# A change to a kernel

A Trainium2 kernel in raw Bass. Each change is traced through the code before it is run; then its result is given, and at the end why.

## The inputs

From the reference program:

~~~python
D_MODEL = 1024
BATCH = 1
SEQ = 256
DEPTH = 2
GRID_W = 64
CTX_LEN = 256
EPS = 1e-6
N_MOD = 9
FFN_HIDDEN = 2816
DA_HEADS = 4
DA_DH = 64
DA_DV = 2 * DA_DH
DA_WIDTH = DA_HEADS * DA_DV
Q_BLOCK = 128
ROPE_BASE = 10000.0
ROPE_PAIRS = DA_DH // 4
HY_WIDTH = 256
HY_ORDER = 2
HY_EMB = 33
HY_BANDS = (HY_EMB - 1) // 2
HY_FILTER_HIDDEN = 64
HY_FAST_DECAY = 0.3
HY_SLOW_DECAY = 1.5
HY_TARGET = 1e-2
SG_WIDTH = 256
SG_GROUPS = 4
SG_CHUNK = 128
N_BRANCH = 3
MIX_WIDTH = DA_WIDTH + HY_WIDTH + SG_WIDTH
HY_OFF = 3 * DA_WIDTH
SG_OFF = HY_OFF + (HY_ORDER + 1) * HY_WIDTH
IN_WIDTH = SG_OFF + 2 * SG_WIDTH
kernel_name = 'hybrid_diffattn_hyena_gmlp_macaron_dit'
_drawn_inputs = setup_inputs
def setup_inputs(seed: int = 0) -> dict:
    key = jax.random.key(seed)
    ks = iter(jax.random.split(key, 32))
    f32 = jnp.float32
    def nrm(shape, scale):
        return jax.random.normal(next(ks), shape, f32) * scale
    L = DEPTH
    return {
        'x': nrm((BATCH, SEQ, D_MODEL), 1.0),
        'c': nrm((BATCH, D_MODEL), 1.0),
        'ctx': nrm((BATCH, CTX_LEN, D_MODEL), 1.0),
        'c_ctx': nrm((D_MODEL,), 1.0),
        'ada_w': nrm((L, D_MODEL, N_MOD * D_MODEL), D_MODEL ** -0.5),
        'ada_b': nrm((L, N_MOD * D_MODEL), 0.02),
        'norm_g': 1.0 + nrm((L, 3, D_MODEL), 0.02),
        'ffn_up': nrm((L, 2, D_MODEL, 2 * FFN_HIDDEN), D_MODEL ** -0.5),
        'ffn_down': nrm((L, 2, FFN_HIDDEN, D_MODEL), FFN_HIDDEN ** -0.5),
        'w_in': nrm((L, D_MODEL, IN_WIDTH), D_MODEL ** -0.5),
        'da_qk_gain': 1.0 + nrm((L, 2, DA_DH), 0.02),
        'da_lambda': nrm((L, 4, DA_DH), 0.1),
        'da_subln': 1.0 + nrm((L, DA_DV), 0.02),
        'hy_conv_w': nrm((L, 3, (HY_ORDER + 1) * HY_WIDTH), 0.5),
        'hy_conv_b': nrm((L, (HY_ORDER + 1) * HY_WIDTH), 0.02),
        'hy_f_w1': nrm((L, HY_EMB, HY_FILTER_HIDDEN), HY_EMB ** -0.5),
        'hy_f_b1': nrm((L, HY_FILTER_HIDDEN), 0.1),
        'hy_f_w2': nrm((L, HY_FILTER_HIDDEN, HY_FILTER_HIDDEN), HY_FILTER_HIDDEN ** -0.5),
        'hy_f_b2': nrm((L, HY_FILTER_HIDDEN), 0.1),
        'hy_f_freq': 1.0 + nrm((L, HY_FILTER_HIDDEN), 0.05),
        'hy_f_w3': nrm((L, HY_FILTER_HIDDEN, 2 * HY_ORDER * HY_WIDTH), HY_FILTER_HIDDEN ** -0.5),
        'hy_skip': nrm((L, HY_ORDER, HY_WIDTH), 0.5),
        'sg_ln_g': 1.0 + nrm((L, SG_WIDTH), 0.02),
        'sg_ln_b': nrm((L, SG_WIDTH), 0.02),
        'sg_w': nrm((L, SG_GROUPS, SG_CHUNK, SG_CHUNK), SG_CHUNK ** -0.5),
        'sg_b': 1.0 + nrm((L, SG_GROUPS, SG_CHUNK), 0.02),
        'gate_w': nrm((L, D_MODEL, N_BRANCH * D_MODEL), D_MODEL ** -0.5),
        'gate_b': nrm((L, N_BRANCH * D_MODEL), 0.02),
        'w_br': nrm((L, MIX_WIDTH, D_MODEL), DA_WIDTH ** -0.5),
        'w_o': nrm((L, D_MODEL, D_MODEL), D_MODEL ** -0.5),
    }
def setup_inputs(seed=0):
    import zlib
    import numpy as np
    out = dict(_drawn_inputs(seed))
    spreads = {}
    factors = {'norm_g': 2.926,
     'da_qk_gain': 8.0,
     'da_subln': 30.92,
     'hy_conv_b': 8.0,
     'hy_f_b1': 4.54,
     'hy_f_b2': 3.886,
     'hy_f_freq': 8.0,
     'sg_ln_g': 8.0,
     'sg_ln_b': 8.0,
     'sg_b': 8.0,
     'gate_b': 8.0}
    for name, (base, spread) in spreads.items():
        noise = np.random.default_rng([zlib.crc32(name.encode()), seed]).standard_normal(out[name].shape)
        drawn = base * np.exp(spread * noise) if base else spread * noise
        out[name] = jnp.asarray(drawn.astype(out[name].dtype))
    for name, factor in factors.items():
        out[name] = (out[name] * factor).astype(out[name].dtype)
    return out
~~~

## The kernel

This version passes the check below. Parts that the changes do not touch are left out, as marked.

~~~python
from contextlib import ExitStack
import math
import numpy as np
import concourse.bass as bass
from concourse import mybir
F32 = mybir.dt.float32
F32R = mybir.dt.float32r
ACT = mybir.ActivationFunctionType
ALU = mybir.AluOpType
AX = mybir.AxisListType
P = 128
D = 1024
KD = D // P
SEQ = 256
TOK = 512
NT = TOK // P
DEPTH = 2
# ... lines 18 to 21 left out
HEADS, DH, DV = 4, 64, 128
DA = HEADS * DV
# ... lines 24 to 37 left out
COLS_A, COLS_B = 120, 32
def lam_init(layer):
    return 0.8 - 0.6 * math.exp(-0.3 * layer)
# ... lines 41 to 44 left out
class Chain:
    def __init__(self, eng, sem):
        self.eng, self.sem, self.n = eng, sem, 0
    def step(self, ins):
        self.n += 1
        return ins.then_inc(self.sem, 1)
    def after(self, back=0):
        self.eng.wait_ge(self.sem, self.n - back)
# ... lines 53 to 56 left out
    for branch, gate, row, pairs in (("c", 2, DA + HYW, 1), ("b", 1, DA, 1), ("a", 0, 0, 2)):
# ... lines 58 to 76 left out
    at = 2
# ... lines 78 to 93 left out
    at = 6
    for step in hyena:
# ... lines 96 to 108 left out
def build(nc, t, out):
    ctx = ExitStack()
    with ctx:
        place_at = [16640]
        def sb(name, shape, dt=F32, at=None):
            size = -(-math.prod(shape[1:]) * 4 // 32) * 32
            where = place_at[0] if at is None else at
            if at is None:
                place_at[0] += size
            assert where + size <= 229344, (name, where + size)
            return nc.alloc_sbuf_tensor_at(name, shape, dt, offset=where)
        def sem(name):
            return ctx.enter_context(nc.semaphore(name))
# ... lines 122 to 135 left out
        lam = sb("lam", [P, DEPTH])
# ... lines 137 to 147 left out
        sq_h = sb("sq_h", [P, KD, TOK], at=h_lo_at)
# ... lines 149 to 159 left out
        lsum = sb("lsum", [P, 2 * DEPTH])
# ... lines 161 to 193 left out
        gate = sb("gate", [P, 4, TOK])
        ws = sb("ws", [P, 4, P], at=gate_at)
        merged_at = place_at[0]
        merged = sb("merged", [P, KD, TOK])
        hy_at = place_at[0]
        hy = sb("hy", [P, 6, TOK])
# ... lines 200 to 205 stand in the diff
        yc_at = place_at[0]
        yc_hi = sb("yc_hi", [P, 2, TOK], F32R)
        sgm = sb("sgm", [P, 2, TOK], at=yc_at)
        sgv_at = place_at[0]
        sgv = sb("sgv", [P, NT, SGW])
        htok = sb("htok", [P, NT, HYW], at=sgv_at)
# ... lines 212 to 234 left out
        ps = ctx.enter_context(nc.psum_tensor("ps", [P, 8, 512], F32))
# ... lines 236 to 264 left out
        lam_v = sem("lam_v")
        lam_a = sem("lam_a")
# ... lines 267 to 286 left out
        def by_layer(name):
# ... lines 288 to 295 stand in the diff
        dft_loaded = sem("dft_loaded")
        conv_ready = by_layer("conv_ready")
        z_ready = by_layer("z_ready")
        qk_normed = by_layer("qk_normed")
        ln_done = by_layer("ln_done")
        ws_ready = sem("ws_ready")
        qkT_ready = by_layer("qkT_ready")
        yc_full = by_layer("yc_full")
# ... lines 304 to 308 left out
        ya_hi_ready = by_layer("ya_hi_ready")
        ya_ready = by_layer("ya_ready")
        htok_ready = by_layer("htok_ready")
        hprod_ready = by_layer("hprod_ready")
        max_ready = by_layer("max_ready")
        exp_ready = by_layer("exp_ready")
        a_ready = by_layer("a_ready")
# ... lines 316 to 321 stand in the diff
        out_turned = sem("out_turned")
# ... lines 323 to 327 left out
        for layer in range(DEPTH):
# ... lines 329 to 335 left out
        FFNS = [(0, 0, TOK), (0, 2, TOK), (1, 0, TOK), (1, 2, SEQ)]
        MIX_T = [TOK, SEQ]
# ... lines 338 to 357 left out
        def _(sp):
            sp.dma_start(ident[:, :], t["ident"]).then_inc(const_loaded, 16)
            for c in range(NT):
                src = (t["x"][0] if c < 2 else t["ctx"][0])[(c % 2) * P:(c % 2 + 1) * P, :]
# ... lines 362 to 378 left out
            def load_ffn(f):
# ... lines 380 to 382 left out
                if f == 0:
                    sp.wait_ge(x0_ready, 2 * NT)
# ... lines 385 to 415 left out
        SCHED = [mix_schedule(T // SEQ) for T in MIX_T]
        SMALL = [small_products(s) for s in SCHED]
        UNITS = [softmax_units(T // SEQ) for T in MIX_T]
        GEMM_AT = {g[0]: n for n, g in enumerate(mix_gemms(0))}
        N_CHUNKS = [T // P for T in MIX_T]
# ... lines 421 to 438 left out
        def power_request(layer, what):
            return sum(len(p) for p in POWERS[:layer]) + POWERS[layer].index(what)
# ... lines 441 to 451 left out
        def _(pool):
# ... lines 453 to 471 left out
            def power(request, cols, first=0):
                pool.wait_ge(ms_ready, request + 1)
                pool.tensor_tensor(rstd[:, first:first + cols], ms[:, first:first + cols], half_pow[:, 0:cols], ALU.pow)\
                    .then_inc(rstd_ready, 1)
# ... lines 476 to 482 left out
            def load_filter(layer):
                if layer == 0:
                    pool.wait_ge(mod_step, ADA_START)
                    pool.wait_ge(lam_v, 2 * DEPTH)
# ... lines 487 to 501 left out
            def load_ada(f):
# ... lines 503 to 509 left out
                for a, b in runs:
                    w_ada, col = t["ada_w"][a // ADA_GROUPS], (a % ADA_GROUPS) * 512
                    v0 = 4 * (a - ADA_START)
                    def unit(i, j, wait):
                        if wait is not None:
                            pool.wait_ge(ada_step, wait)
                        src = w_ada[2 * j * P:(2 * j + 2) * P, bass.ds(i * 512 + col, 512)]
                        pool.dma_start(ada_raw[:, j % 2, :].rearrange("p (k n) -> p k n", k=2),
                                       src.rearrange("(k p) n -> p k n", p=P)).then_inc(ada_loaded[j % 2], 16)
# ... lines 519 to 525 left out
            def load_mix_constants(layer):
# ... lines 527 to 534 left out
                               .partition_broadcast(P)).then_inc(n, 16)
                for g in range(4):
# ... lines 537 to 542 stand in the diff
                    for c in range(2):
                        pool.dma_start(dft[:, c, way, :, :], t["dft"][way, c * P:(c + 1) * P]).then_inc(dft_loaded, 16)
# ... lines 545 to 547 left out
            for layer in range(DEPTH):
                add_squares(3 * layer, TOK, sq_h)
                power(power_request(layer, "ffn_a"), NT)
# ... lines 551 to 554 left out
                add_squares(3 * layer + 1, TOK, sq_h)
                power(power_request(layer, "mix"), NT)
                load_mix_constants(layer)
# ... lines 558 to 567 stand in the diff
                power(power_request(layer, "ffn_b"), NT)
                if layer == 0:
# ... lines 570 to 572 left out
        def _(act):
            act.dma_start(crow[0:KD, :], t["c"].rearrange("a (k p) -> (a k) p", p=P)).then_inc(c_loaded, 16)
            act.dma_start(crow[KD:, :], t["c_ctx"].rearrange("(k p) -> k p", p=P)).then_inc(c_loaded, 16)
# ... lines 576 to 583 stand in the diff
                if step < 2:
                    act.activation(f_sin[:, step, :], f_arg[:, :], ACT.Sin).then_inc(flt_a, 1)
                elif step < 6:
                    c, way = (step - 2) // 2, step % 2
                    act.activation(tmag[:, c, way, :], taps[:, c, way, :], ACT.Abs).then_inc(flt_a, 1)
            def split_high(w, slot, cols=512, wait=None, free=None):
# ... lines 590 to 592 left out
                src = raw[:, slot, :].rearrange("p (k n) -> p k n", k=2)[:, :, 0:cols]
                dst = w_hi[:, slot, :].rearrange("p (k n) -> p k n", k=2)[:, :, 0:cols]
                act.activation(dst, src, ACT.Copy).then_inc(hi_ready, 1)
# ... lines 596 to 604 left out
            def copy_rows2(i):
                act.wait_ge(rows2_done, i + 1)
                act.activation(rows2[:, i, :], ps[0:2, 4 + i, :], ACT.Copy).then_inc(rows2_out, 1)
            def norm(n, T, squares):
                for k in range(KD):
                    if n == 0:
                        act.wait_ge(x0_ready, 2 * NT)
                    else:
# ... lines 613 to 618 stand in the diff
                        split_high(v, v % SLOTS, 512, 32 * (v // SLOTS + 2))
                    copy_rows2(2)
                for k in range(KD):
                    act.wait_ge(hf_step, HF_FULL(n, k))
                    act.activation(h_hi[:, k, 0:T], hf[:, k % 3, 0:T], ACT.Copy).then_inc(h_hi_ready, 1)
            def ffn(f):
                layer, sub, T = FFNS[f]
                w0 = ffn_first[f]
                def drain_up(g, parity):
# ... lines 628 to 633 left out
                    for i in range(2):
                        act.wait_ge(uf_ready, g * 2 + (KF * f + i + 1))
                        dst = u_hi[:, bass.ds(g * 2 + i, 1), 0:T] if not isinstance(g, int) else u_hi[:, 2 * g + i:2 * g + i + 1, 0:T]
                        act.activation(dst, uf[:, i:i + 1, 0:T], ACT.Copy).then_inc(u_hi_ready, 1)
# ... lines 638 to 657 left out
            def mix(layer):
                T, nc_, S = MIX_T[layer], N_CHUNKS[layer], MIX_T[layer] // SEQ
# ... lines 660 to 664 left out
                for name, _, _, _, pairs, _ in mix_gemms(layer)[:4]:
# ... lines 666 to 669 left out
                    for i in range(in_tiles(layer, name)):
                        if name in ("k", "q"):
                            col = DA if name == "k" else 0
                            tile_in(name, i)
                            act.activation(qk[:, i, col:col + DA], ps[:, bank0 + i, :], ACT.Copy)\
                                .then_inc(drained[layer][name], 1)
                        elif name == "v":
                            tile_in(name, i)
                            act.activation(vtok[:, i, :], ps[:, bank0 + i, :], ACT.Copy).then_inc(drained[layer][name], 1)
                        elif name == "sgv":
                            tile_in(name, i)
                            act.activation(sgv[:, i, :], ps[:, bank0 + i, 0:SGW], ACT.Gelu)\
                                .then_inc(drained[layer][name], 1)
                def drain_features(name):
                    for i in range(4):
# ... lines 685 to 694 stand in the diff
                    act.wait_ge(small_done[layer], small[step] + 1)
                    return ps[:, 4 + 2 * (small[step] % 2):6 + 2 * (small[step] % 2), :]
                def free(step):
                    return slot_free[layer][small[step] % 2]
                for step in SCHED[layer]:
                    kind = step[0]
                    if kind == "pair":
                        split_ahead(w)
                        w += 1
                    elif kind == "drain":
                        name = step[1]
                        if name[0] == "f":
                            drain_features(name)
                            if name == "f1":
                                for i in range(2):
                                    act.wait_ge(yc_full[layer], i + 1)
                                    act.activation(yc_hi[:, i, 0:T], sgu[:, i, 0:T], ACT.Copy)\
                                        .then_inc(yc_hi_ready[layer], 1)
                        elif name.startswith("gate_"):
                            branch, g = "abc".index(name[5]), int(name[6])
                            for i in range(4):
                                tile_in(name, i)
                                if name == "gate_c0":
# ... lines 718 to 724 stand in the diff
                                               bias=A[:, col:col + 1]).then_inc(drained[layer][name], 1)
                    elif kind == "qk_turn":
                        c, bank = step[1], small_in(step)
                        if c < nc_:
                            act.activation(qT[:, :, c * P:(c + 1) * P], bank[:, 0, :].rearrange("p (h n) -> p h n", h=HEADS),
                                           ACT.Copy)
                        act.activation(kT[:, :, c * P:(c + 1) * P], bank[:, 1, :].rearrange("p (h n) -> p h n", h=HEADS),
                                       ACT.Copy).then_inc(qkT_ready[layer], 1)
# ... lines 733 to 750 left out
                    elif kind == "turn":
# ... lines 752 to 754 left out
                        act.activation(aT[:, :], bank[:, 0, :], ACT.Copy).then_inc(aT_ready[layer], 1)
# ... lines 756 to 775 left out
                    elif kind == "h_inv" and step[1] == 1 and step[2] == S - 1:
                        act.wait_ge(yb_full, layer + 1)
                        act.activation(yb_hi[:, :, 0:T], hy[:, 0:2, 0:T], ACT.Copy).then_inc(yb_hi_ready, 1)
                    elif kind == "y_turn":
                        c, bank = step[1], small_in(step)
                        for i in range(2):
                            ins = act.activation(ya_hi[:, :, (2 * c + i) * P:(2 * c + i + 1) * P],
                                                 bank[:, i, :].rearrange("p (h n) -> p h n", h=HEADS),
                                                 ACT.Copy, scale=B[:, 28:29])
                        ins.then_inc(ya_hi_ready[layer], 1)
# ... lines 786 to 792 stand in the diff
                        split_ahead(w)
                        w += 1
            for layer in range(DEPTH):
                norm(3 * layer, TOK, sq_h)
                ffn(2 * layer)
                norm(3 * layer + 1, TOK, sq_h)
                mix(layer)
                norm(3 * layer + 2, MIX_T[layer], sq_m)
                ffn(2 * layer + 1)
        @block.tensor
        def _(pe):
# ... lines 804 to 824 left out
            def ada0_group(i, q):
                if i == 0:
                    pe.wait_ge(sil_ready, 1)
                pe.wait_ge(ada0_loaded[q], 16)
                for k in range(KD):
                    ins = pe.matmul(ps[0:2, 4 + i, :], sil_c[:, k, :], ada0[:, q, k * 512:(k + 1) * 512],
                                    start=k == 0, stop=k == KD - 1)
                ins.then_inc(rows2_done, 1)
# ... lines 833 to 843 left out
            def filter_step(layer, step):
# ... lines 845 to 865 left out
                else:
                    fc, part = (step - 7) // 2, (step - 7) % 2
# ... lines 868 to 872 left out
            def norm_sums(n, T, squares):
                nt = T // P
                if n > 0:
                    pe.wait_ge(x_ready, KD * (n - 1) + 4)
                    pe.wait_ge(ada_taken, sum(ADA_FFN_GROUPS[:(2 * n + 1) // 3]))
                else:
                    pe.wait_ge(prm_ready, 1)
                for k in (0, 4, 5, 6, 7):
                    if k == 0:
                        pe.wait_ge(squares_added, 3 * (n + 1))
                    else:
                        pe.wait_ge(squared, KD * n + k + 1)
                    for c in range(nt):
                        ins = pe.matmul(ps[:, MISC, c:c + 1], squares[:, k, c * P:(c + 1) * P], ones[:, 0:1],
                                        start=k == 0 and c == 0, stop=k == KD - 1, skip_group_check=True)
                ins.then_inc(sums_done, 1)
            def norm_spread(n, T):
# ... lines 890 to 902 stand in the diff
            fold_sums(4, acc0).then_inc(ada0_done, 1)
# ... lines 904 to 908 left out
            def feature_pair(w, offsets, banks, moving, k0, T, first, last, done, before=None, chunk=None):
# ... lines 910 to 926 left out
            def ffn(f):
# ... lines 928 to 937 left out
                def up_group(g, parity, w_at, fold_before):
# ... lines 939 to 944 left out
                    for j in range(4):
                        middle, after = filter_steps(f, g, j)
# ... lines 947 to 953 left out
                        ins = feature_pair(w_at + j, up_tiles(), banks, H, 2 * j, T, j == 0, j == 3, tile_done[f],
                                           before=first_pair if j == 0 else steps_in_middle,
# ... lines 956 to 970 left out
                for half in range(2):
# ... lines 972 to 977 left out
                    def down_pair(w, k0, w_value, u_value, first, last):
# ... lines 979 to 981 left out
                        ins = feature_pair(w, (0, P, 2 * P, 3 * P), banks, U, k0, T, first, last, tile_done[f],
                                           before=first_pair if first else None)
# ... lines 984 to 994 left out
            def mix(layer):
                T, nc_, S = MIX_T[layer], N_CHUNKS[layer], MIX_T[layer] // SEQ
# ... lines 997 to 1001 left out
                def token_pair(name, j, w):
# ... lines 1003 to 1005 left out
                    for i in range(tiles):
                        if j == 0 and GEMM_AT[name] >= 2:
                            before = mix_gemms(layer)[GEMM_AT[name] - 2][0]
                            if i < in_tiles(layer, before):
                                pe.wait_ge(drained[layer][before], i + 1)
# ... lines 1011 to 1019 left out
                def mix_pair(name, j, w, banks, moving, before, chunk=None):
                    last = j == gemms[name][4] - 1
                    feature_pair(w, (0, P, 2 * P, 3 * P), banks, moving, 2 * j, T, j == 0, last, done,
                                 before=before if j == 0 else None, chunk=chunk).then_inc(pair_used, 1)
# ... lines 1024 to 1028 left out
                def small_at(step):
                    n = small[step]
                    if n < 2:
                        pe.wait_ge(drained[layer]["sgv"], nc_)
                        pe.wait_ge(drained[layer]["q"], nc_)
# ... lines 1034 to 1037 left out
                for step in SCHED[layer]:
                    kind = step[0]
                    if kind == "pair":
                        name, j = step[1:]
# ... lines 1042 to 1051 stand in the diff
                            branch = name[3]
                            if j == 0:
                                pe.wait_ge({"a": ya_ready[layer], "b": yb_ready, "c": yc_ready[layer]}[branch],
                                           {"a": S, "b": layer + 1, "c": 2}[branch])
# ... lines 1056 to 1060 left out
                    if kind in ("drain", "heads"):
# ... lines 1062 to 1067 left out
                    elif kind == "qk_turn":
                        c = step[1]
                        pe.wait_ge(qk_normed[layer], NT + min(c + 1, nc_))
# ... lines 1071 to 1074 left out
                    elif kind == "sg_mix":
                        pe.wait_ge(ln_done[layer], nc_)
# ... lines 1077 to 1095 left out
                    elif kind == "mixv":
                        qcs, key0, h = units[step[1]]
                        pe.wait_ge(aT_ready[layer], step[1] + 1)
                        pe.wait_ge(drained[layer]["v"], 4)
# ... lines 1100 to 1102 left out
                                ins = pe.matmul(bank[:, 0, i * DV:(i + 1) * DV], aT[:, (i * n + k) * P:(i * n + k + 1) * P],
                                                vtok[:, key0 + k, h * DV:(h + 1) * DV], start=k == 0, stop=k == n - 1)
# ... lines 1105 to 1111 stand in the diff
                            for i in range(2):
                                ins = transpose(bank[:, c // 2, (c % 2) * HYW + i * P:(c % 2) * HYW + (i + 1) * P],
                                                hy[:, 2 * order + i, c * P:(c + 1) * P], P)
                    elif kind == "h_fwd":
# ... lines 1116 to 1118 left out
                        for part in range(2):
# ... lines 1120 to 1124 left out
                    elif kind == "h_inv":
                        _, order, s = step
                        pe.wait_ge(hprod_ready[layer], order * S + s + 1)
# ... lines 1128 to 1140 left out
                for g in range(2):
                    for j in range(4):
# ... lines 1143 to 1146 left out
                        def before(m):
                            if g == 1:
                                pe.wait_ge(drained[layer]["br_a1"], m + 1)
# ... lines 1150 to 1174 left out
        def _(dve):
            chain = Chain(dve, v_step)
            def link(ins):
                chain.step(ins)
                chain.after()
            dve.memset(ms[:, :], 1.0).then_inc(v_step, 1)
# ... lines 1181 to 1186 left out
            def take_parameters():
# ... lines 1188 to 1192 left out
                for layer in range(DEPTH):
                    col = prm[:, layer, COLS_A + 28:COLS_A + 29]
                    ins = dve.tensor_scalar(col, col, 1.0 - lam_init(layer), None, ALU.mult)
                    link(ins) if layer == 0 else ins.then_inc(prm_ready, 1)
                dve.wait_ge(prm_ready, 1)
            flat_mod = mod[:, :, :, :].rearrange("p l c s -> p (l c) s")
            def partial_sums(acc, src, k, sem, before, first):
                for s in range(2):
                    if first:
                        ins = dve.tensor_scalar(acc[:, s, :], src, sil_c[:, k, s:s + 1], None, ALU.mult)
                    else:
                        dve.wait_ge(sem, before + (s - 1))
# ... lines 1205 to 1207 left out
            def sum_group(q):
                dve.wait_ge(ada0_loaded[q], 16)
                dve.wait_ge(sil_ready, 1)
                for k in range(KD):
                    partial_sums(acc0, ada0[:, q, k * 512:(k + 1) * 512], k, acc0_step, 2 * k, k == 0)
            take_parameters()
            dve.wait_ge(lv_loaded, 16)
            for layer in range(DEPTH):
                pairs = lv[:, layer, :, :].rearrange("p (i j) n -> p i j n", j=2)
# ... lines 1217 to 1228 stand in the diff
            def filter_step(layer, step):
                v0, p0 = FLT_V * layer, FLT_P * layer
                Bc = prm[:, layer, COLS_A:]
# ... lines 1232 to 1252 left out
                else:
                    fc, part = (step - 7) // 2, (step - 7) % 2
# ... lines 1255 to 1270 left out
            def norm_scale(n, T, request):
                nt = T // P
                dve.wait_ge(sums_done, n + 1)
                dve.tensor_scalar(ms[:, 0:nt], ps[:, MISC, 0:nt], 1.0 / D, EPS, ALU.mult, ALU.add).then_inc(ms_ready, 1)
# ... lines 1275 to 1278 left out
            def norm_apply(n, T):
                S = T // SEQ
                layer, sub = n // 3, n % 3
                dve.wait_ge(rstd_spread, n + 1)
                def low(k):
                    dve.wait_ge(h_hi_ready, KD * n + k + 1)
                    dve.tensor_tensor(h_lo[:, k, 0:T], hf[:, k % 3, 0:T], h_hi[:, k, 0:T].bitcast(F32),
                                      ALU.subtract).then_inc(h_ready, 1)
                for k in range(KD):
# ... lines 1288 to 1290 left out
                    dve.wait_ge(hf_step, HF_FULL(n, k) - S)
                    for s in range(S):
                        part = hf[:, k % 3, s * SEQ:(s + 1) * SEQ]
# ... lines 1294 to 1307 left out
            def ffn(f):
                layer, sub, T = FFNS[f]
                w0, n, S = ffn_first[f], 3 * (f // 2) + 2 * (f % 2), FFNS[f][2] // SEQ
# ... lines 1311 to 1384 left out
            def residual(n, k, bank, S):
                for s in range(S):
                    part = x[:, k, s * SEQ:(s + 1) * SEQ]
# ... lines 1388 to 1390 left out
            def mix(layer):
                T, nc_, S = MIX_T[layer], N_CHUNKS[layer], MIX_T[layer] // SEQ
                w = mix_first[layer]
                small, units = SMALL[layer], UNITS[layer]
                Bc = prm[:, layer, COLS_A:]
                drain = drained[layer]
# ... lines 1397 to 1399 left out
                def head_squares(name, c):
                    is_k = name == "k"
                    dve.wait_ge(drain[name], c + 1)
                    chain.after()
                    src = qk[:, c, DA * is_k:DA * is_k + DA]
# ... lines 1405 to 1407 left out
                    dve.tensor_scalar(mean, mean, 1.0 / DH, EPS, ALU.mult, ALU.add).then_inc(ms_ready, 1)
                def head_norm(name, c):
# ... lines 1410 to 1412 left out
                    dve.wait_ge(rstd_ready, power_request(layer, f"{name}{c}") + 1)
                    part = qk[:, c, DA * is_k:DA * is_k + DA]
                    heads = part.rearrange("p (h n) -> p h n", n=DH)
# ... lines 1416 to 1436 left out
                    dve.tensor_tensor(x2, x2, t1, ALU.add).then_inc(qk_normed[layer], 1)
                    dve.wait_ge(qk_normed[layer], NT * (not is_k) + c + 1)
                def ln_stats(c):
                    if c == 0:
                        dve.wait_ge(drain["sgv"], nc_)
                    link(dve.bn_stats(stats[:, c, 0:6], sgv[:, c, :]))
                    chain.step(dve.bn_aggr(stats[:, c, 6:8], stats[:, c, 0:6]))
                    if c == nc_ - 1:
                        chain.after()
                        dve.tensor_scalar(ms[:, 0:nc_], stats[:, 0:nc_, 7], EPS, None, ALU.add).then_inc(ms_ready, 1)
                def ln_apply(c):
                    if c == 0:
                        dve.wait_ge(rstd_ready, power_request(layer, "ln") + 1)
                    part = sgv[:, c, :]
# ... lines 1451 to 1462 stand in the diff
                for c in range(nc_):
                    extras["v", c] += [(head_squares, "q", c)]
                    extras[(("sgv", 1), ("sgv", 3), ("f0", 0), ("f0", 1))[c]] = [(head_norm, "q", c)]
                for name in ("k", "q", "v", "sgv"):
                    for j in range(4):
                        split_ahead(w)
                        w += 1
# ... lines 1470 to 1494 stand in the diff
                    for i in range(2):
                        dve.wait_ge(yc_hi_ready[layer], i + 1)
                        dve.tensor_tensor(yc_lo[:, i, 0:T], sgu[:, i, 0:T], yc_hi[:, i, 0:T].bitcast(F32),
                                          ALU.subtract).then_inc(yc_ready[layer], 1)
# ... lines 1499 to 1503 left out
                for step in SCHED[layer]:
                    kind = step[0]
                    if kind == "pair":
                        split_ahead(w)
# ... lines 1508 to 1517 stand in the diff
                        for i in range(4):
                            dve.wait_ge(drain["gate_" + name[3:]], i + 1)
                            tile_in(name, i)
                            part = merged[:, 4 * g + i, 0:T]
                            gated = (gate_a1 if name == "br_a1" else gate)[:, i, 0:T]
# ... lines 1523 to 1530 stand in the diff
                        dve.wait_ge(ws_ready, layer + 1)
                        dve.sem_inc(free(step), 1)
                    elif kind == "sg_mix":
                        bank = small_in(step)
                        for i in range(2):
                            ins = dve.tensor_tensor(sgm[:, i, 0:T].rearrange("p (c n) -> p c n", n=P),
                                                    bank[:, i, 0:T].rearrange("p (c n) -> p c n", n=P),
                                                    sgb[:, i, :].unsqueeze(1).broadcast_to([P, nc_, P]), ALU.add)
# ... lines 1539 to 1588 left out
                    elif kind == "h_inv":
# ... lines 1590 to 1597 left out
                        for i in range(2):
                            dst = hy[:, 2 + i, at] if order == 0 else hy[:, i, at]
# ... lines 1600 to 1609 left out
                        if order == 1 and s == S - 1:
                            dve.wait_ge(yb_hi_ready, layer + 1)
                            dve.tensor_tensor(yb_lo[:, :, 0:T], hy[:, 0:2, 0:T], yb_hi[:, :, 0:T].bitcast(F32),
                                              ALU.subtract).then_inc(yb_ready, 1)
# ... lines 1614 to 1618 left out
                    elif kind == "y_turn":
                        c = step[1]
                        dve.wait_ge(rstd_ready, power_request(layer, f"head{c}") + 1)
                        for i in range(2):
                            part = o_tok[2 * c + i][:, :].rearrange("p (h n) -> p h n", n=DV)
# ... lines 1624 to 1638 left out
                for k in range(KD):
                    dve.wait_ge(m_hi_ready[layer], k + 1)
                    dve.tensor_tensor(h_lo[:, k, 0:T], merged[:, k, 0:T], h_hi[:, k, 0:T].bitcast(F32),
                                      ALU.subtract).then_inc(m_ready[layer], 1)
                for g in range(2):
# ... lines 1644 to 1646 left out
                    for m in range(4):
                        tile_in(f"o{g}", m)
                        residual(3 * layer + 1, 4 * g + m, 4 - 4 * g + m, S)
            def take_group(q, bank):
# ... lines 1651 to 1658 stand in the diff
                        split_low(v % SLOTS, 512, v + 1)
                dve.wait_ge(ada0_done, n + 1)
# ... lines 1661 to 1700 left out
    at = np.arange(n)
# ... lines 1702 to 1714 left out
~~~

## The check

Each version is built for the chip and then run in the instruction-level simulator with its race detector on. The run must end, and the outputs must be finite and agree with the reference within bounds. A version can fail by a data race, a semaphore race, a deadlock, NaN or inf, wrong values, a read of memory that it has not written, or a refusal by the build. The simulator fills memory that was never written with NaN and refuses most reads of bytes that still belong to an earlier tile.

## Change 1, to the kernel above

~~~diff
--- before.py
+++ after.py
@@ -200,6 +200,7 @@
         yb_lo = sb("yb_lo", [P, 2, TOK], F32R, at=hy_at)
         yb_hi = sb("yb_hi", [P, 2, TOK], F32R, at=hy_at + 4096)
         gate_a1 = sb("gate_a1", [P, 4, TOK], at=hy_at)
+        u_raw = [sb(f"u_raw{c}", [P, TOK], at=merged_at + (c if c < 4 else c + 2) * TOK * 4) for c in range(6)]
         sgu_at = place_at[0]
         sgu = sb("sgu", [P, 2, TOK])
         yc_lo = sb("yc_lo", [P, 2, TOK], F32R, at=sgu_at)
@@ -288,8 +289,7 @@
             return [sem(f"{name}_{layer}") for layer in range(DEPTH)]
         mix_done = by_layer("mix_done")
         drained = [{g[0]: sem(f"drained_{g[0]}_{layer}") for g in mix_gemms(layer)[:-2]} for layer in range(DEPTH)]
-        for layer in range(DEPTH):
-            drained[layer]["f1_gelu"] = sem(f"drained_f1_gelu_{layer}")
+        taps_done = by_layer("taps_done")
         small_done = by_layer("small_done")
         slot_free = [[sem(f"slot_free{b}_{layer}") for b in range(2)] for layer in range(DEPTH)]
         mixc_loaded = sem("mixc_loaded")
@@ -316,6 +316,7 @@
         aT_ready = by_layer("aT_ready")
         o_ready = by_layer("o_ready")
         o_normed = by_layer("o_normed")
+        merged_added = sem("merged_added")
         m_hi_ready = by_layer("m_hi_ready")
         m_ready = by_layer("m_ready")
         v_step = sem("v_step")
@@ -537,6 +538,13 @@
                     pool.dma_start(sgb[64 * (g % 2):64 * (g % 2) + 64, g // 2, :],
                                    t["sg_b"][layer, g].partition_broadcast(64)).then_inc(n, 16)
                 pool.dma_start(ws[:, :, :], t["sg_w"][layer].rearrange("g i j -> i g j")).then_inc(n, 16)
+            def add_branch(layer, name):
+                T = MIX_T[layer]
+                for i in range(4):
+                    pool.wait_ge(drained[layer][name], i + 1)
+                    part = merged[:, 4 * int(name[4]) + i, 0:T]
+                    gated = (gate_a1 if name == "br_a1" else gate)[:, i, 0:T]
+                    pool.tensor_tensor(part, part, gated, ALU.add).then_inc(merged_added, 1)
             def load_dft(layer):
                 pool.wait_ge(qkT_ready[layer], 4)
                 for way in range(2):
@@ -558,10 +566,13 @@
                 for name in ("k", "q"):
                     for c in range(NT if name == "k" else N_CHUNKS[layer]):
                         power(power_request(layer, f"{name}{c}"), 8, 16 * c + 8 * (name == "k"))
+                power(power_request(layer, "ln"), NT)
                 load_dft(layer)
-                power(power_request(layer, "ln"), NT)
-                for s in range(MIX_T[layer] // SEQ):
-                    power(power_request(layer, f"head{s}"), 8)
+                for step in SCHED[layer]:
+                    if step[0] == "heads":
+                        power(power_request(layer, f"head{step[1]}"), 8)
+                    elif step in (("drain", "br_b0"), ("drain", "br_b1"), ("drain", "br_a0"), ("drain", "br_a1")):
+                        add_branch(layer, step[1])
                 if layer == 0:
                     load_filter(1)
                 add_squares(3 * layer + 2, MIX_T[layer], sq_m)
@@ -576,8 +587,6 @@
             act.wait_ge(c_turned, 1)
             act.activation(sil_c[:, :, :].rearrange("p k s -> p s k"),
                            ps[:, 6, 0:2 * KD].rearrange("p (s k) -> p s k", s=2), ACT.Silu).then_inc(sil_ready, 1)
-            act.wait_ge(lam_v, 2 * DEPTH)
-            act.activation(lsum[:, :], lsum[:, :], ACT.Exp).then_inc(lam_a, 1)
             def filter_step(layer, step):
                 if step < 6:
                     act.wait_ge(flt_v, FLT_V * layer + FLT_V_BEFORE[step + 1])
@@ -613,6 +622,8 @@
                         act.wait_ge(x_ready, KD * (n - 1) + k + 1)
                     act.activation(squares[:, k, 0:T], x[:, k, 0:T], ACT.Square).then_inc(squared, 1)
                 if n == 0:
+                    act.wait_ge(lam_v, 2 * DEPTH)
+                    act.activation(lsum[:, :], lsum[:, :], ACT.Exp).then_inc(lam_a, 1)
                     copy_rows2(0)
                     copy_rows2(1)
                     for v in range(LOOK):
@@ -685,10 +696,12 @@
                         tile_in(name, i)
                         if name == "f1" and i >= 2:
                             act.activation(sgu[:, i - 2, 0:T], ps[:, i, 0:T], ACT.Gelu)\
-                                .then_inc(drained[layer]["f1_gelu"], 1)
+                                .then_inc(drained[layer][name], 1)
                         else:
                             c = i if name == "f0" else 4 + i
-                            act.activation(hy[:, c, 0:T], ps[:, i, 0:T], ACT.Identity,
+                            act.activation(u_raw[c][:, 0:T], ps[:, i, 0:T], ACT.Copy).then_inc(drained[layer][name], 1)
+                            act.wait_ge(drained[layer][name], i + 1)
+                            act.activation(hy[:, c, 0:T], u_raw[c][:, 0:T], ACT.Identity,
                                            bias=B[:, 18 + c:19 + c], scale=B[:, 6 + c:7 + c])\
                                 .then_inc(conv_ready[layer], 1)
                 def small_in(step):
@@ -718,7 +731,10 @@
                                     act.wait_ge(ws_ready, layer + 1)
                                 elif name != "gate_a1":
                                     before = {"gate_c1": "br_c0", "gate_b0": "br_c1", "gate_b1": "br_b0", "gate_a0": "br_b1"}
-                                    act.wait_ge(drained[layer][before[name]], i + 1)
+                                    if before[name][3] == "c":
+                                        act.wait_ge(drained[layer][before[name]], i + 1)
+                                    else:
+                                        act.wait_ge(merged_added, 16 * layer + 4 * (before[name] == "br_b1") + i + 1)
                                 col = 96 + branch * KD + g * 4 + i
                                 dst = gate_a1 if name == "gate_a1" else gate
                                 act.activation(dst[:, i, 0:T], ps[:, i, 0:T], ACT.Sigmoid,
@@ -786,7 +802,7 @@
                 for k in range(KD):
                     if k == 0:
                         tile_in("gate_a1", 3)
-                    act.wait_ge(drained[layer]["br_a0" if k < 4 else "br_a1"], k % 4 + 1)
+                    act.wait_ge(merged_added, 16 * layer + 8 + k + 1)
                     act.activation(h_hi[:, k, 0:T], merged[:, k, 0:T], ACT.Copy).then_inc(m_hi_ready[layer], 1)
                 for g in range(2):
                     for j in range(4):
@@ -890,13 +906,13 @@
                 pe.wait_ge(diag_ready, NT * n + T // P)
                 pe.matmul(ps[:, MISC, 0:T], ones[:, :], diag[:, 0:T], start=True, stop=True).then_inc(rstd_spread, 1)
             pe.wait_ge(ones_set, 2)
+            ada0_group(0, 0)
             turn_rows()
-            norm_sums(0, TOK, sq_h)
-            ada0_group(0, 0)
-            norm_spread(0, TOK)
             ada0_group(1, 1)
             turn_rows2(0)
+            norm_sums(0, TOK, sq_h)
             ada0_group(2, 3)
+            norm_spread(0, TOK)
             turn_rows2(1)
             pe.wait_ge(acc0_step, 16)
             pe.wait_ge(mod_step, 1)
@@ -1042,10 +1058,7 @@
                         pe.wait_ge(lo_ready, w + 1)
                         before = "v" if name == "f0" else mix_gemms(layer)[GEMM_AT[name] - 1][0]
                         def tile_drained(m):
-                            if before == "f1" and m >= 2:
-                                pe.wait_ge(drained[layer]["f1_gelu"], m - 1)
-                            else:
-                                pe.wait_ge(drained[layer][before], m + 1)
+                            pe.wait_ge(drained[layer][before], m + 1)
                         if name[0] in "fg":
                             mix_pair(name, j, w, (0, 1, 2, 3), H, tile_drained)
                         else:
@@ -1105,7 +1118,7 @@
                     elif kind == "h_turn":
                         order = step[1]
                         if order == 0:
-                            pe.wait_ge(drained[layer]["f0"], 2)
+                            pe.wait_ge(taps_done[layer], 2)
                         else:
                             pe.wait_ge(z_ready[layer], S)
                         for c in range(nc_):
@@ -1217,12 +1230,6 @@
                 dve.tensor_tensor(pairs[:, :, 0, :], pairs[:, :, 0, :], pairs[:, :, 1, :], ALU.mult).then_inc(lam_v, 1)
                 dve.wait_ge(lam_v, 2 * layer + 1)
                 dve.tensor_reduce(lsum[:, 2 * layer:2 * layer + 2], pairs[:, :, 0, :], AX.X, ALU.add).then_inc(lam_v, 1)
-            dve.wait_ge(lam_a, 1)
-            for layer in range(DEPTH):
-                dve.scalar_tensor_tensor(lam[:, layer:layer + 1], lsum[:, 2 * layer + 1:2 * layer + 2],
-                                         -lam_init(layer), lsum[:, 2 * layer:2 * layer + 1],
-                                         ALU.add, ALU.subtract).then_inc(v_step, 1)
-                chain.n += 1
             MAGIC = 1.5 * 2.0 ** 23
             TURN = (6.28125, 1.9340515136718750e-3, 2.0 * math.pi - 6.28125 - 1.9340515136718750e-3)
             SIN_MAX = 3.1415925
@@ -1451,12 +1458,22 @@
                     link(dve.tensor_scalar(part, part, stats[:, c, 6:7], rstd[:, c:c + 1], ALU.subtract, ALU.mult))
                     link(dve.tensor_tensor(part, part, ln_g[:, :], ALU.mult))
                     dve.tensor_tensor(part, part, ln_b[:, :], ALU.add).then_inc(ln_done[layer], 1)
-                def ln_all():
+                def each_chunk(step):
                     for c in range(nc_):
-                        ln_stats(c)
-                    for c in range(nc_):
-                        ln_apply(c)
-                extras = {("f0", 3): [(ln_all,)]}
+                        step(c)
+                def outer_taps(c):
+                    dve.wait_ge(conv_ready[layer], c + 1)
+                    for tap, to, of in ((0, slice(1, SEQ), slice(0, SEQ - 1)), (2, slice(0, SEQ - 1), slice(1, SEQ))):
+                        dst, src = [v.rearrange("p (s n) -> p s n", s=S)[:, :, cut]
+                                    for v, cut in ((hy[:, c, 0:T], to), (u_raw[c][:, 0:T], of))]
+                        ins = dve.scalar_tensor_tensor(dst, src, Bc[:, 6 * tap + c:6 * tap + c + 1], dst,
+                                                       ALU.mult, ALU.add)
+                        if tap == 0:
+                            link(ins)
+                    ins.then_inc(taps_done[layer], 1)
+                extras = {("f0", 2): [(each_chunk, ln_stats)], ("f0", 3): [(each_chunk, ln_apply)]}
+                for c, at in enumerate((("f1", 0), ("f1", 1), ("f1", 2), ("f1", 3), ("gate_c0", 0), ("gate_c0", 1))):
+                    extras[at] = [(outer_taps, c)]
                 for c in range(NT):
                     extras["q", c] = [(head_squares, "k", c)]
                     extras["v", c] = [(head_norm, "k", c)]
@@ -1470,25 +1487,10 @@
                         for what, *args in extras.get((name, j), []):
                             what(*args)
                     bank0 = 4 * (GEMM_AT[name] % 2)
-                def drain_features(name):
-                    for i in range(4 if name == "f0" else 2):
-                        c = i if name == "f0" else 4 + i
-                        dve.wait_ge(conv_ready[layer], c + 1)
-                        for tap, to, of in ((0, slice(1, SEQ), slice(0, SEQ - 1)), (2, slice(0, SEQ - 1), slice(1, SEQ))):
-                            for s in range(S):
-                                dst = hy[:, c, s * SEQ + to.start:s * SEQ + to.stop]
-                                src = ps[:, i, s * SEQ + of.start:s * SEQ + of.stop]
-                                ins = dve.scalar_tensor_tensor(dst, src, Bc[:, 6 * tap + c:6 * tap + c + 1], dst,
-                                                               ALU.mult, ALU.add)
-                                if tap == 0 or s < S - 1:
-                                    chain.step(ins)
-                                if tap == 0 and s == S - 1:
-                                    chain.after()
-                        ins.then_inc(drain[name], 1)
                 def gate_spatial():
                     for i in range(2):
                         if i == 0:
-                            dve.wait_ge(drain["f1_gelu"], 2)
+                            dve.wait_ge(drain["f1"], 4)
                             chain.after()
                         dve.tensor_tensor(sgu[:, i, 0:T], sgm[:, i, 0:T], sgu[:, i, 0:T], ALU.mult)\
                             .then_inc(yc_full[layer], 1)
@@ -1508,10 +1510,8 @@
                         w += 1
                         for what, *args in extras.get(step[1:], []):
                             what(*args)
-                    elif kind == "drain" and step[1][0] == "f":
-                        drain_features(step[1])
-                        if step[1] == "f1":
-                            gate_spatial()
+                    elif step == ("drain", "f1"):
+                        gate_spatial()
                     elif kind == "drain" and step[1].startswith("br_"):
                         name = step[1]
                         branch, g = name[3], int(name[4])
@@ -1523,8 +1523,7 @@
                             if branch == "c":
                                 dve.tensor_tensor(part, gated, ps[:, i, 0:T], ALU.mult).then_inc(drain[name], 1)
                             else:
-                                link(dve.tensor_tensor(gated, gated, ps[:, i, 0:T], ALU.mult))
-                                dve.tensor_tensor(part, part, gated, ALU.add).then_inc(drain[name], 1)
+                                dve.tensor_tensor(gated, gated, ps[:, i, 0:T], ALU.mult).then_inc(drain[name], 1)
                     elif kind == "ws_turn":
                         bank = small_in(step)
                         dve.tensor_copy(wsT[:, :, :].rearrange("p g n -> p (g n)"), bank[:, 0, :]).then_inc(ws_ready, 1)
@@ -1651,8 +1650,14 @@
                 dve.tensor_tensor(flat_mod[:, 4 * q:4 * q + 4, :], ps[:, bank, 0:8].rearrange("p (t s) -> p t s", s=2),
                                   ada_bias[:, 4 * q:4 * q + 4].unsqueeze(2).broadcast_to([P, 4, 2]), ALU.add)\
                     .then_inc(mod_step, 1)
+            dve.wait_ge(lam_a, 1)
+            for layer in range(DEPTH):
+                dve.scalar_tensor_tensor(lam[:, layer:layer + 1], lsum[:, 2 * layer + 1:2 * layer + 2],
+                                         -lam_init(layer), lsum[:, 2 * layer:2 * layer + 1],
+                                         ALU.add, ALU.subtract).then_inc(v_step, 1)
+                chain.n += 1
+            sum_group(2)
             norm_scale(0, TOK, power_request(0, "ffn_a"))
-            sum_group(2)
             for n, (q, bank) in enumerate(((0, 4), (1, 5), (2, 4), (3, 6))):
                 if n == 3:
                     for v in range(LOOK):
~~~

### Trace

1. Inventory, in diff order.
- `u_raw`: six [P,512] fp32 views on `merged` slots 0-3, 6 and 7.
- `f1_gelu` semaphores go; `taps_done` (two) and `merged_added` (one) arrive.
- Pool gains `add_branch`: `merged` += `gate` or `gate_a1`. The `ln` power moves ahead of `load_dft`, and the head powers follow SCHED.
- ACT: the lambda Exp moves into `norm(0)`; the f0/f1 drain goes PSUM -> `u_raw` -> `hy`; the gate waits and the `h_hi` wait use `merged_added`.
- PE: start-up order changes, `tile_drained` is simplified, `h_turn` waits on `taps_done`.
- DVE: the `lam` write moves, `ln_all` is split, `outer_taps` replaces `drain_features`, the branch add leaves, `sum_group(2)` and `norm_scale` swap.

2. Addresses. `merged` is 8*512*4 = 16384 bytes per partition. `u_raw[3]` ends at 8192; `u_raw[4]` starts at 6*2048 = 12288; `u_raw[5]` ends at 16384. All lie inside `merged`, so no space is added. Whether another view shares slots 0-3, 6 and 7 during f0 and f1 is in left-out lines; skipping 4 and 5 suggests a live tenant there, but that is not shown.

3. Feature drain, layer 0, c=0. ACT writes `u_raw[0]` from bank 0 and increments `drained["f0"]` to 1, then waits for `i + 1` = 1 before Identity reads it. The same-engine read-after-write is closed by that wait. At i=3 the value is 4. For f1, i=0 and 1 give 1 and 2 by Copy, and i=2 and 3 give 3 and 4 by Gelu. PE's `pe.wait_ge(drained[layer][before], m + 1)` covers m=0..3 in that order, and only ACT reads these banks now. `gate_spatial` waits for `drain["f1"]` >= 4, after both `sgu` tiles.

4. Taps. `outer_taps(0)` sits at pair ("f1",0) and needs `conv_ready` >= 1; c=3 needs 4; c=4 and 5 at ("gate_c0",0) and ("gate_c0",1) need 5 and 6, which ACT gives as `c = 4 + i`. Tap 0 ends in `link`, so tap 2 reads a finished `dst`. With S=2 the view is [P,2,255]; with S=1 it is [P,1,255]. The segment edges match the old loops, and the arithmetic is unchanged because Copy carries fp32. Each c adds one to `taps_done`; PE transposes `hy[0]` and `hy[1]` after 2.

5. Could DVE stall in `outer_taps(4)` while ACT waits in f1 for `yc_full`? ACT raises `conv_ready` to 5 and 6 at i=0 and 1, before its `yc_full` wait, so neither placement of the drain step makes that cycle. `split_ahead` precedes the extras, so PE's pair already has its low half.

6. Overwrite of `u_raw` by `merged`. DVE's br_c0 writes slots 0-3 and br_c1 slots 4-7. The last DVE read of `u_raw[5]` is at ("gate_c0",1), before br_c1 overwrites it; br_c0 waits for `gate_c0` drains and br_c1 for `gate_c1` drains. ACT's own reads precede `conv_ready`, which DVE took. For layer 1, ACT has waited for all 16 adds and read `merged` itself; DVE's last read raises `m_ready`, and the residuals follow on DVE before ACT's next norm passes `x_ready`.

7. Branch adds. `merged_added` goes 1-4 for br_b0, 5-8 for br_b1, 9-16 for br_a0 and br_a1, taking the drains in that order. ACT `gate_b1` tile i waits for `i + 1`, `gate_a0` for `4 + i + 1`; each overwritten `gate` tile has been read by Pool. `gate_a1` is a separate buffer from `gate`, placed at `hy_at`. `h_hi` waits for 8+k+1: 9 at k=0, 16 at k=7. Layer 1 adds 16, so its first wait is 17. Bases agree.

8. Does Pool read `merged` before DVE's product lands? For br_b1, `gate_b0` waited on br_c1's drains, DVE's br_b0 waited on `gate_b0`, and br_b1 comes later. For br_b0, `gate_c1` waited on br_c0. For Pool's second add to one slot: `gate_a0` tile i waits for `merged_added`, DVE waits for that gate, and Pool waits for DVE's drain. br_a1 comes after br_a0 tile 3, which required 8 adds. The read-after-write is thus ordered without relying on Pool program order, which the Trainium skill's GPSIMD page says is no barrier between cores. Each core also stays on its own partitions here.

9. Legality: Pool's operands are `merged` and `gate`, all SBUF fp32; no PSUM. DVE still reads PSUM only once in the product.

10. Released waits. PE bank reuse needs only DVE's product to have read the bank, which `drained[br_*]` still marks. DVE's `h_lo` reads `merged` after `m_hi_ready`, which inherits the Pool wait. The next `ws` DMA into `gate` is issued by Pool after `add_squares`, behind ACT, hence behind all adds.

11. Pool order. `ln` now precedes `load_dft`. Its `ms_ready` comes at ("f0",2), after `head_norm` q3 at ("f0",1), so columns 0-3 of `ms` and `rstd` are free, and `ln_apply` at ("f0",3) waits for the power. It does not depend on `qkT_ready`, so the move removes a wait rather than closing a cycle. Head powers share SCHED with DVE; where DVE raises `ms_ready` for heads is in left-out lines.

12. Start-up. `ada0_group(0, 0)` now precedes `turn_rows` and waits for `sil_ready`, which needs `c_turned`. Is `c_turned` raised inside `turn_rows`? Its body is left out, as are PE lines 804-824; that would be a deadlock, but no printed line shows it. `turn_rows2(0)` needs `copy_rows2(0)`, which follows ACT's squares and the Exp. Exp needs `lam_v` = 4, after `take_parameters`; neither needs `norm_sums`. Group 2 writes bank 6 before `norm_spread`. Before the change it also followed the spread without a shown wait, while DVE could still read MISC. If MISC were 6, that spread would already be destroyed, so the banks appear distinct.

13. Lambda. `lsum` is a separate buffer; DVE waits `lam_a` >= 1 before `lam`, and `chain.n` still rises by one per write. `lam` is for the mixer, later. `sum_group(2)` needs only a load and `sil_ready`, so the swap makes no printed cycle.

14. Weighing: no printed access is unordered. The riskiest new access is Pool's in-place add, closed by the `merged_added` waits on ACT and the drain waits on Pool. The remaining exposure is a hidden tenant of `merged` and the unseen `turn_rows`. The forecast is a pass.

Verdict before the run: it passes the check (chance of passing: 73 in 100).

### Result

The version passed the check.

## Why change 1 passed

A near version failed with a data race:

~~~text
PsumBankConflict: PSUM bank conflict (core 0): PE WRITE(ps) and the earlier Activation READ(ps) both use PSUM bank 0, partitions 0-31, and nothing orders them: the earlier instruction is Activation instruction #206 and engine PE is only synchronized with Activation instructions through #205.
Prior Instruction I-2518 : ACT Activation out=[dt.float32@hy_110_set:[[3072, 128], [1, 512]]] in=[dt.float32@ps_set:[[4096, 128], [1, 512]], dt.float32@prm_57_set+138:[[304, 128], [1, 1]], dt.float32@prm_57_set+126:[[304, 128], [1, 1]], 0] func=ActivationFunctionType.Identity  update:S[conv_ready_0]++1
[cut]
~~~

From that version to this one:

~~~diff
--- before.py
+++ after.py
@@ -701,5 +701,6 @@
                             c = i if name == "f0" else 4 + i
                             act.activation(u_raw[c][:, 0:T], ps[:, i, 0:T], ACT.Copy).then_inc(drained[layer][name], 1)
-                            act.activation(hy[:, c, 0:T], ps[:, i, 0:T], ACT.Identity,
+                            act.wait_ge(drained[layer][name], i + 1)
+                            act.activation(hy[:, c, 0:T], u_raw[c][:, 0:T], ACT.Identity,
                                            bias=B[:, 18 + c:19 + c], scale=B[:, 6 + c:7 + c])\
                                 .then_inc(conv_ready[layer], 1)
~~~

The easiest place to break is the early release of the feature banks. Before the change, DVE raised `drained` only after `dve.wait_ge(conv_ready[layer], c + 1)` and its own PSUM taps, so the increment covered the Identity's bank read too. Now the Copy raises it, and PE's `pe.wait_ge(drained[layer][before], m + 1)` lets the next product write bank i once that Copy has finished. This is sound because the Copy is the last reader: Identity takes `u_raw[c][:, 0:T]`, and `outer_taps` also reads `u_raw`. `act.wait_ge(drained[layer][name], i + 1)` orders the Copy's SBUF write before Identity reads it.

In the near version Identity still read `ps[:, i, 0:T]` after the releasing Copy. Its operands at prm +138 and +126 are `COLS_A` + 18 and + 6, so this is c = 0, tile 0 of f0 in layer 0, in bank 0. The message has PE synchronized through Activation #205, likely the Copy, while #206, the Identity, still reads. The PE instruction is not named; likely it is f1's first product.

The deciding rule is in the message and the PSUM page: two engines on one bank and quadrant must be ordered. On a chip such an overlap raises `PSUM_COLLISION`; neither version was run there.

The trace in hindsight. The forecast was right. Step 3 decided it: only ACT reads these banks, the Copy releases them, and Identity reads `u_raw[0]` after the wait for 1. It did not say outright that an Identity still reading the bank would outlive the release, which is the near version's fault. The simulator pass settles, for the simulator, the hidden tenant of `merged` in step 2, the `turn_rows` cycle and the bank of MISC in step 12, and the head powers' order in step 11. Those rested on left-out lines, as did the `add_squares` ordering in step 10.

To carry over. When a PSUM bank's release moves to an earlier instruction, list every later reader of that bank, on the same engine too, and check that each either now reads the SBUF copy, ordered behind the copy (here by a wait for it), or is itself ordered before the bank's next writer.
